# A change to a kernel

A Trainium2 kernel in Tile. Each change is traced through the code before it is run; then its result is given, and at the end why.

## The inputs

From the reference program:

~~~python
D_MODEL = 1024
BATCH = 1
SEQ = 512
DEPTH = 1
GRID_W = 64
N_HEADS = 16
HEAD_DIM = D_MODEL // N_HEADS
ATTN_WIDTH = N_HEADS * HEAD_DIM
WIN_ROWS = 8
WIN_COLS = 16
Q_COLS = 16
K_COLS = 32
N_CBLK = GRID_W // Q_COLS
LRU_WIDTH = D_MODEL
LRU_BLOCKS = 16
LRU_BLOCK = LRU_WIDTH // LRU_BLOCKS
LRU_C = 8.0
CONV_W = 4
CONV_LEFT = 2
D_FF = 2816
FFN_RES = 0.5
EPS = 1e-6
IN_WIDTH = 2 * LRU_WIDTH + 3 * ATTN_WIDTH + 2 * D_MODEL
kernel_name = 'hybrid_rglru_natten_macaron_block'
_drawn_inputs = setup_inputs
def setup_inputs(seed: int = 0) -> dict:
    key = jax.random.key(seed)
    ks = jax.random.split(key, 20)
    f32 = jnp.float32
    nrm = lambda k, shape, s: jax.random.normal(k, shape, f32) * s
    u = jax.random.uniform(ks[10], (DEPTH, 2, LRU_WIDTH), f32, minval=0.9, maxval=0.999)
    sg = u ** (1.0 / LRU_C)
    lru_lambda = jnp.log(sg) - jnp.log1p(-sg)
    return {
        'x': jax.random.normal(ks[0], (BATCH, SEQ, D_MODEL), f32),
        'norm_ffn1': 1.0 + nrm(ks[1], (DEPTH, D_MODEL), 0.02),
        'w_ffn1_gu': nrm(ks[2], (DEPTH, D_MODEL, 2 * D_FF), D_MODEL ** -0.5),
        'w_ffn1_down': nrm(ks[3], (DEPTH, D_FF, D_MODEL), D_FF ** -0.5),
        'norm_mix': 1.0 + nrm(ks[4], (DEPTH, D_MODEL), 0.02),
        'w_in': nrm(ks[5], (DEPTH, D_MODEL, IN_WIDTH), D_MODEL ** -0.5),
        'conv_w': nrm(ks[6], (DEPTH, CONV_W, LRU_WIDTH), CONV_W ** -0.5),
        'conv_b': nrm(ks[7], (DEPTH, LRU_WIDTH), 0.01),
        'lru_w_gates': nrm(ks[8], (DEPTH, 2, 2, LRU_BLOCKS, LRU_BLOCK, LRU_BLOCK), LRU_BLOCK ** -0.5),
        'lru_b_gates': nrm(ks[9], (DEPTH, 2, 2, LRU_WIDTH), 0.1),
        'lru_lambda': lru_lambda,
        'q_norm': 1.0 + nrm(ks[11], (DEPTH, HEAD_DIM), 0.02),
        'k_norm': 1.0 + nrm(ks[12], (DEPTH, HEAD_DIM), 0.02),
        'rel_pos_bias': nrm(ks[13], (DEPTH, N_HEADS, 2 * WIN_ROWS - 1, 2 * WIN_COLS - 1), 0.1),
        'w_out': nrm(ks[14], (DEPTH, D_MODEL, D_MODEL), D_MODEL ** -0.5),
        'norm_ffn2': 1.0 + nrm(ks[15], (DEPTH, D_MODEL), 0.02),
        'w_ffn2_gu': nrm(ks[16], (DEPTH, D_MODEL, 2 * D_FF), D_MODEL ** -0.5),
        'w_ffn2_down': nrm(ks[17], (DEPTH, D_FF, D_MODEL), D_FF ** -0.5),
    }
def setup_inputs(seed=0):
    import zlib
    import numpy as np
    out = dict(_drawn_inputs(seed))
    spreads = {}
    factors = {'norm_ffn1': 5.866,
     'norm_mix': 6.441,
     'lru_b_gates': 4.611,
     'q_norm': 8.0,
     'k_norm': 8.0,
     'rel_pos_bias': 26.106,
     'norm_ffn2': 24.843,
     'conv_b': 5.657}
    for name, (base, spread) in spreads.items():
        noise = np.random.default_rng([zlib.crc32(name.encode()), seed]).standard_normal(out[name].shape)
        drawn = base * np.exp(spread * noise) if base else spread * noise
        out[name] = __import__('jax').numpy.asarray(drawn.astype(out[name].dtype))
    for name, factor in factors.items():
        out[name] = (out[name] * factor).astype(out[name].dtype)
    return out
~~~

## The kernel

This version passes the check below. Parts that the changes do not touch are left out, as marked.

~~~python
from contextlib import ExitStack, nullcontext
import numpy as np
import concourse.bass as bass
import concourse.tile as tile
from concourse import mybir
from concourse._compat import with_exitstack
from concourse.masks import make_identity
F32 = mybir.dt.float32
F32R = mybir.dt.float32r
AF = mybir.ActivationFunctionType
ALU = mybir.AluOpType
PSUM = bass.MemoryType.PSUM
AX = mybir.AxisListType
P = 128
T = 512
D = 1024
KT = D // P
DFF = 2816
FT = DFF // P
NH = 16
HD = 64
EPS = 1e-6
ROWS, GW = 8, 64
NCB, QC = 4, 16
KSTART = [0, 8, 24, 40]
BIAS = [slice(0, 192), slice(192, 448), slice(192, 448), slice(448, 640)]
EDGE = {0: (((0, 1), (1, 0)), 2), 3: (((2, 1), (1, 2)), 0)}
G = 8 * ROWS
SSTART = {0: 0, 3: 32}
CONV_W = 4
C_G1, C_GM, C_G2 = 0, 8, 16
C_CW, C_CB = 24, 56
C_BG = 64
C_LAM = 96
C_QN, C_KN = 112, 113
NSMALL = 114
LEAD_W = {0: 1, 1: 1, 2: 2, 4: 4}
NLEAD = 6
NPLAIN = 4, 0
DTAIL = 3
EHALF = 5
AHEAD = 4
NWARM = 8
GB_BATCH = (range(0, 4), range(4, 6), range(6, 7), range(7, 8))
ATT_LAG = 2, 2
LRU_PLAN = [
    ("root", range(4), range(39, 47)),
    ("scan", range(4), (42, 43, 44, 46, 47, 48, 49, 50)),
    ("cut", range(8), (0, 3, 8, 13, 18, 23, 41, 45)),
    ("fetch", range(8), (0, 4, 9, 14, 19, 24, 44, 48)),
    ("gates", range(8), (2, 7, 12, 17, 22, 27, 47, 51)),
    ("decay", range(4), range(29, 37)),
# ... lines 53 to 61 left out
RATE = {
# ... lines 63 to 68 left out
def block_kernel(ctx: ExitStack, tc, a, out):
    nc = tc.nc
    const = ctx.enter_context(tc.tile_pool(name="const", bufs=1))
    wpool = ctx.enter_context(tc.tile_pool(name="wpool", bufs=3))
    xpool = ctx.enter_context(tc.tile_pool(name="xpool", bufs=1))
    big = ctx.enter_context(tc.tile_pool(name="big", bufs=1))
    tiny = ctx.enter_context(tc.tile_pool(name="tiny", bufs=2))
    acc = ctx.enter_context(tc.tile_pool(name="acc", bufs=4, space=PSUM))
    aux = ctx.enter_context(tc.tile_pool(name="aux", bufs=4, space=PSUM))
    dram = ctx.enter_context(tc.tile_pool(name="dram", bufs=1, space=bass.MemoryType.DRAM))
    uid = [0]
    mark = {}
    def nm(s):
        uid[0] += 1
        return f"{s}_{uid[0]}"
    NBIG = 43
    def big_t(dt=F32, shape=(P, T), n="b"):
        return big.tile(list(shape), dt, tag="big", bufs=NBIG, name=nm(n))
    def pair_t():
        return big.tile([P, 2, T], F32, tag="pair", bufs=4, name=nm("pair"))
    def acc_t():
        return acc.tile([P, T], F32, tag="acc", name=nm("acc"))
    def aux_t():
        return aux.tile([P, T], F32, tag="aux", name=nm("aux"))
    small = const.tile([P, NSMALL], F32, name="small")
    nc.scalar.dma_start(small, a["small"])
    xd = dram.tile([KT, P, T], F32, name="xd")
    vd = [dram.tile([ROWS, GW, T], F32, name=nm("vd")) for _ in range(2)]
    xres = [None] * KT
    ident = const.tile([P, P], F32, name="ident")
    make_identity(nc, ident)
    ones = const.tile([P, P], F32, name="ones")
    nc.vector.memset(ones, 1.0)
    for _ in range(NWARM):
        nc.tensor.matmul(aux_t()[:, :P], ones, ones, start=True, stop=True)
    warm = const.tile([P, 1], F32, name="warm")
    nc.scalar.activation(warm, ones[:, 0:1], AF.Sqrt)
    def split(raw, H, L, act=True):
        if act:
            nc.scalar.activation(H, raw, AF.Copy)
        else:
            nc.vector.tensor_copy(H, raw)
        return nc.vector.tensor_tensor(L, raw, H.bitcast(F32), ALU.subtract)
    nld = [0]
    def raw_t():
        return wpool.tile([P, 1024], F32, tag="wraw", bufs=3, name=nm("wraw"))
    def hl_t():
        return (wpool.tile([P, 1024], F32R, tag="wh", bufs=4, name=nm("wh")),
                wpool.tile([P, 1024], F32R, tag="wl", bufs=4, name=nm("wl")))
    def load_w(src, n, act=True):
        raw = raw_t()
        H, L = hl_t()
        s = slice(0, n)
        ld = nc.sync.dma_start(raw[:, s], src[:, s])
        if nld[0] < 8:
            tc.keep_in_program_order(ld)
        nld[0] += 1
        with tc.high_priority():
            split(raw[:, s], H[:, s], L[:, s], act)
        return H, L
    def mm3(ps, wh, wl, xh, xl, first, last, skip=False):
        nc.tensor.matmul(ps, wh, xh, start=first, stop=False, skip_group_check=skip)
        nc.tensor.matmul(ps, wh, xl, start=False, stop=False, skip_group_check=skip)
        mark["mm"] = nc.tensor.matmul(ps, wl, xh, start=False, stop=last, skip_group_check=skip)
    def feat_chunk(src, nk, xh, xl, ps, k0, ktot, act=True, mid=None):
        H, L = load_w(src, nk * P, act)
        for k in range(nk):
            s = slice(k * P, (k + 1) * P)
            kk = k0 + k
            mm3(ps, H[:, s], L[:, s], xh[kk], xl[kk], kk == 0, kk == ktot - 1)
            if mid is not None and k == nk // 2 - 1:
                weave(mid)
    def make_xg(gcol, tag):
        xh, xl = [], []
        for k in range(KT):
            xh.append(xpool.tile([P, T], F32R, tag=f"xh{k}", name=nm("xh")))
            xl.append(xpool.tile([P, T], F32R, tag=f"xl{k}", name=nm("xl")))
        ssum = xpool.tile([P, T], F32, tag="ssum", name=nm("ssum"))
        def one(k):
            g = small[:, gcol + k : gcol + k + 1]
            x = xres[k]
            nc.scalar.activation(xh[k], x, AF.Copy, scale=g)
            return nc.vector.scalar_tensor_tensor(xl[k], x, g, xh[k].bitcast(F32), ALU.mult, ALU.subtract)
        def square(k):
            x = xres[k]
            if k == 0:
                nc.scalar.activation(ssum, x, AF.Square)
            else:
                sq = big_t(n="xsq")
                nc.scalar.activation(sq, x, AF.Square)
                nc.vector.tensor_tensor(ssum, ssum, sq, ALU.add)
        return xh, xl, ssum, one, square
    def rstd(ssum, lead=False):
        rcol, vx = rcol_of(ssum, lead)
        return spread(rcol), rcol, vx
    def rcol_of(ssum, lead=False, prev=None):
        pc = aux_t()
        vx = tiny.tile([P, NCB], F32, tag="vx", name=nm("vx"))
        if lead:
            for j in range(NCB):
                nc.tensor.matmul(pc[:, j : j + 1], ssum[:, j * P : (j + 1) * P], ones[:, 0:1], start=True, stop=True)
            nc.vector.tensor_scalar(vx, pc[:, 0:NCB], 1.0 / D, EPS, ALU.mult, ALU.add)
        else:
            for j in range(NCB):
                mm = nc.tensor.transpose(pc[:, j * P : (j + 1) * P], ssum[:, j * P : (j + 1) * P], ident)
                if prev is not None:
                    after(mm, prev)
            nc.vector.reduce_sum(vx, pc.rearrange("p (j f) -> p j f", j=NCB), axis=AX.X)
            nc.vector.tensor_scalar(vx, vx, 1.0 / D, EPS, ALU.mult, ALU.add)
        rcol = tiny.tile([P, NCB], F32, tag="rcol", name=nm("rcol"))
# ... lines 179 to 181 left out
    def spread(rcol, r=None, prev=None):
        ps = aux_t()
        for j in range(NCB):
            mm = nc.tensor.transpose(ps[:, j * P : (j + 1) * P], rcol[:, j : j + 1].to_broadcast([P, P]), ident)
            if prev is not None:
                after(mm, prev)
        if r is None:
            r = xpool.tile([P, T], F32, tag="rstd", name=nm("rstd"))
        nc.scalar.activation(r, ps, AF.Copy)
        return r
    def after(i, prev, sync=False):
        i, prev = getattr(i, "ins", i), getattr(prev, "ins", prev)
        tc.add_manual_dep(i, prev.name, mybir.DependencyInfo(
            mybir.DependencyClass.Sync if sync else mybir.DependencyClass.NoSync, mybir.DependencyReason.DATA), reason="order")
    def hold(i):
        after(i, mark["mm"])
        return i
    def sub(out_, in0, in1, neg=False):
        if neg:
            nc.vector.scalar_tensor_tensor(out_, in0, -1.0, in1, ALU.mult, ALU.subtract)
        else:
            nc.vector.tensor_tensor(out_, in0, in1, ALU.subtract)
    FORMS = "s1", "s2", "s4", "s3"
    def make_forms(xg):
        half = T // 2
        F, S = {}, {n: [] for n in FORMS}
        def raw(n, k):
            if k % 2 == 0:
                F[n, k // 2] = big_t(n=n, shape=(P, 2, half))
            x1, x2 = xg[k], xg[k + 4]
            f = F[n, k // 2][:, k % 2]
            if n == "s1":
                sub(f, x2[:, half:], x1[:, half:])
            elif n == "s2":
                sub(f, F["s1", k // 2][:, k % 2], x1[:, :half], True)
            elif n == "s4":
                sub(f, F["s2", k // 2][:, k % 2], x2[:, :half], True)
            else:
                sub(f, x1[:, :half], x1[:, half:])
        def cut(n):
            H, L = (big_t(F32R, n=n, shape=(P, 2, half)) for _ in range(2))
            mark["cut", n] = split(F[n, len(S[n]) // 2], H, L)
            S[n] += [(H[:, i], L[:, i]) for i in range(2)]
        return S, raw, cut
    def strassen(src, units, A, r, hs, ahead, late=None):
        half = T // 2
        prev = {}
        line, in_line = [], late is not None
        view = lambda t: t.rearrange("p (m t) -> p m t", m=2)
        def product(ps, w, form, first, last):
            H, L = w
            for m in range(2):
                o = ps[:, m * half : (m + 1) * half]
                for k in range(4):
                    c = slice((m * 4 + k) * P, (m * 4 + k + 1) * P)
                    xh_, xl_ = A[form][k]
                    for w_, x_ in ((H, xh_), (H, xl_), (L, xh_)):
                        mm = nc.tensor.matmul(
                            o, w_[:, c], x_, start=first and m + k == 0 and w_ is H and x_ is xh_,
                            stop=m + k == 4 and w_ is L, skip_group_check=True)
                        if line:
                            after(mm, line.pop())
            if in_line:
                line.append(mm)
        def operand(raw, form=None):
            w = hl_t()
            with tc.high_priority():
                lo = split(raw, *w)
            if form is not None:
                after(lo, mark["cut", form])
            return w
        def gate(t, tok):
            rr = r[:, tok].unsqueeze(1).to_broadcast([P, 2, half])
            s_ = big_t(n="s")
            nc.vector.tensor_tensor(view(s_), view(t), rr, ALU.mult)
            nc.scalar.activation(s_, s_, AF.Silu)
            return s_
        def put(u, s_, t, tok):
            for m in range(2):
                c = slice(m * half, (m + 1) * half)
                mark["h"] = nc.vector.tensor_tensor(hs[u * 2 + m][:, tok], s_[:, c], t[:, c], ALU.mult)
        def last_product(p):
            product(p["Z"], p["w"](), "a22", False, True)
            put(p["u"], gate(p["Z"], slice(half, T)), p["u7"], slice(half, T))
        def begin(u):
            a_ = raw_t()
            nc.sync.dma_start(a_, src[u, 0])
            Z = acc_t()
            product(Z, operand(a_), "a11", True, False)
            p1 = big_t(n="p1")
            with tc.high_priority():
                nc.scalar.activation(p1, Z, AF.Copy)
            return a_, Z, p1
        def add(u, t, i):
            with tc.high_priority():
                nc.gpsimd.dma_start(t, src[u, i], accum_op=ALU.add)
        def after_sum(t, o, form=None):
            with tc.high_priority():
                i = nc.vector.tensor_tensor(t, t, o, ALU.add)
            if form is not None:
                after(i, mark["cut", "s1"])
            return operand(t, form)
        def behind(u, form):
            return form if late is not None and u == 0 else None
        begun = {u: begin(u) for u in range(2)} if late is not None else {}
        first = set(begun)
        for u in range(units):
# ... lines 289 to 296 left out
            for t, i in ((d, 1), (b_, 3), (c, 2)):
                nc.sync.dma_start(t, src[u, i])
            X, Y = acc_t(), aux_t()
            hs += [big_t(n="h") for _ in range(2)]
            last = u == units - 1
            def gate1():
                product(Y, w_c, "a12", True, True)
                nc.vector.tensor_tensor(p1, p1, Y, ALU.add)
                return None if u == 0 and late is not None else gate(p1, slice(0, half))
# ... lines 306 to 335 left out
    def ffn(wgu, ws, wd, xh, xl, S, ssum, plain, res, emit_out, lead=None, end=None):
# ... lines 337 to 378 left out
        def chunk(i):
            if i in pre:
                return pre.pop(i)
            ps = acc_t()
            feat_chunk(wgu[i], KT, xh, xl, ps, 0, KT)
            return ps
# ... lines 385 to 396 left out
        half = T // 2
        quarter = lambda k0, tok: [(xh[k][:, tok], xl[k][:, tok]) for k in range(k0, k0 + 4)]
        A = {"a11": quarter(0, slice(0, half)), "a12": quarter(4, slice(0, half)),
# ... lines 400 to 402 left out
        def ahead(n):
            while len(cuts) < min(n, len(order)):
                qk = order[len(cuts)]
                cuts[qk] = big_t(F32R, n="hh"), big_t(F32R, n="hl")
                split(hs[qk[1]], *cuts[qk])
        if r is None:
            r = xpool.tile([P, T], F32, tag="rstd", name=nm("rstd"))
# ... lines 410 to 413 left out
        for q in range(2):
# ... lines 415 to 422 left out
            def put_in(i, k, last=FT - 1):
                H, L = ws_[k // 2]
                c = slice((k % 2) * T + i * P, (k % 2) * T + (i + 1) * P)
                mm3(ps[i], H[:, c], L[:, c], *cuts[q, k], k == 0, k == last)
            def put_half(o, i, k, tok, first, last):
                H, L = ws_[k // 2]
                c = slice((k % 2) * T + i * P, (k % 2) * T + (i + 1) * P)
                mm3(o, H[:, c], L[:, c], *(t[:, tok] for t in cuts[q, k]), first, last, True)
            for j in range(FT // 2):
# ... lines 432 to 448 left out
        for k in range(FT - 2 * DTAIL, k0):
            put_in(i, k, k0 - 1)
        t, o, p2 = big_t(n="dn"), big_t(n="o"), aux_t()[:, :half]
        t0, t1 = slice(0, half), slice(half, T)
        def scaled(p, tok):
            nc.vector.scalar_tensor_tensor(t[:, tok], p, -0.5, r[:, tok], ALU.mult, ALU.mult)
# ... lines 455 to 468 left out
    def weave(rate):
        for ln, n in rate.items():
            q = lanes[ln]
            due[ln] += n
            while due[ln] >= 1 and q:
                try:
                    next(q[0])
                    due[ln] -= 1
                except StopIteration:
                    q.pop(0)
            if not q:
                due[ln] = 0.0
    def until(ln, done):
        while lanes[ln] and not done():
            weave({ln: 1.0})
    xh, xl, ssum, one, square = make_xg(C_G1, "a")
    def load_pairs():
        for k in range(KT):
            if k % 2 == 0:
                q = pair_t()
            xres[k] = q[:, k % 2]
    load_pairs()
    def scaled(gcol, k):
        t = big_t(n="xg")
        nc.scalar.activation(t, xres[k], AF.Copy, scale=small[:, gcol + k : gcol + k + 1])
        return t
    class Forms:
        def __init__(self, gcol):
            self.gcol, self.xg = gcol, []
            self.S, self.raw, self.cut = make_forms(self.xg)
        def tile(self, k):
            self.xg.append(scaled(self.gcol, k))
            if k >= KT // 2:
                for n in FORMS:
                    self.raw(n, k - KT // 2)
        def finish(self):
            for n in FORMS:
                self.cut(n)
    forms = Forms(C_G1)
    def lead_step(k):
        square(k)
        forms.tile(k)
    def lead(k):
        tc.keep_in_program_order(nc.sync.dma_start(xres[k], a["x"][k]))
    nxt = {}
    def out1(m, ps):
        if not nxt:
            nxt["v"] = make_xg(C_GM, "b")
        nc.vector.tensor_tensor(xres[m], ps, xres[m], ALU.add)
        nxt["v"][3](m)
        nxt["v"][4](m)
        nc.sync.dma_start(xd[m], xres[m])
    ffn(a["w1gu"], a["w1s"], a["w1d"], xh, xl, forms.S, ssum, NPLAIN[0], lambda m: a["x"][m], out1,
        (lead, one, lead_step, lambda: (forms.finish(), forms.finish())))
    xh, xl, ssum = nxt["v"][:3]
    lam = small[:, C_LAM : C_LAM + 16]
    nlam = const.tile([P, 16], F32, name="nlam")
    after(nc.vector.tensor_scalar(nlam, lam, -1.0, None, ALU.mult), mark["h"])
    ab = const.tile([P, 16], F32, name="ab")
    nc.vector.tensor_tensor(ab, lam, nlam, ALU.max)
    ex = const.tile([P, 16], F32, name="ex")
    nc.scalar.activation(ex, ab, AF.Exp, scale=-1.0)
    z = const.tile([P, 16], F32, name="z")
    nc.vector.tensor_scalar(z, ex, 2.0, None, ALU.add)
    nc.vector.reciprocal(z, z)
    nc.vector.tensor_tensor(z, z, ex, ALU.mult)
    z2 = const.tile([P, 16], F32, name="z2")
    nc.vector.tensor_tensor(z2, z, z, ALU.mult)
    pol = const.tile([P, 16], F32, name="pol")
    nc.vector.memset(pol, 1.0 / 17)
    for d in (15, 13, 11, 9, 7, 5, 3, 1):
        nc.vector.tensor_tensor(pol, pol, z2, ALU.mult)
        nc.vector.tensor_scalar(pol, pol, 1.0 / d, None, ALU.add)
    nc.vector.tensor_tensor(pol, pol, z, ALU.mult)
    sp = const.tile([P, 16], F32, name="sp")
    nc.vector.tensor_scalar(sp, nlam, 0.0, None, ALU.max)
    nc.vector.scalar_tensor_tensor(sp, pol, 2.0, sp, ALU.mult, ALU.add)
    sp4 = const.tile([P, 16], F32, name="sp4")
    nc.vector.tensor_scalar(sp4, sp, 4.0, None, ALU.mult)
    sn8 = const.tile([P, 16], F32, name="sn8")
    nc.vector.tensor_scalar(sn8, sp, -8.0, None, ALU.mult)
    gq8 = const.tile([P, 1], F32, name="gq8")
    nc.vector.tensor_scalar(gq8, small[:, C_QN : C_QN + 1], HD**-0.5, None, ALU.mult)
    gk = small[:, C_KN : C_KN + 1]
    state = {}
    def perm(ap):
        return ap.rearrange("p (r j c) -> p j r c", r=ROWS, j=NCB)
    def blk(ap):
        return ap.rearrange("p (j r c) -> p j r c", r=ROWS, j=NCB)
    xc = [None] * KT
    def conv(f, ps, r):
        xp = big.tile([P, T + 4], F32, tag="xp", bufs=2, name=nm("xp"))
        nc.gpsimd.memset(xp[:, 0:2], 0.0)
        nc.gpsimd.memset(xp[:, T + 2 : T + 4], 0.0)
        with tc.high_priority():
            nc.vector.tensor_tensor(perm(xp[:, 2 : T + 2]), blk(ps), blk(r), ALU.mult)
        y = big_t(n="xc")
        w = lambda k: small[:, C_CW + f * 4 + k : C_CW + f * 4 + k + 1]
        nc.scalar.activation(y, xp[:, 0:T], AF.Identity, scale=w(0), bias=small[:, C_CB + f : C_CB + f + 1])
        for k in range(1, CONV_W):
            mark["xr"] = nc.vector.scalar_tensor_tensor(y, xp[:, k : k + T], w(k), y, ALU.mult, ALU.add)
        xc[f] = y
    def lru():
        got, evicted, cuts, wts, fwd = {}, [], {}, {}, {}
        run = [None, None, None]
        def act(kind, i):
            hold(i)
            if kind == "tanh":
                kind = "exp" if run[0] == "sqrt" else run[0]
            if kind != run[0]:
                run[0], run[2] = kind, run[1]
            if run[2] is not None:
                after(i, run[2])
            run[1] = i
        def fetch(f):
            wts[f] = load_w(a["wgate"][f], 2 * P)
        def cut(f):
            cuts[f] = big_t(F32R, n="ch"), big_t(F32R, n="cl")
            split(xc[f], *cuts[f])
        def gates(f):
            ps = [[aux_t() for _ in range(2)] for _ in range(2)]
            W, X = wts.pop(f), cuts.pop(f)
            mm = None
            for d in range(2):
                c = slice(d * P, (d + 1) * P)
                for w, x in ((0, 1), (1, 0), (0, 0)):
                    for b in range(2):
                        o = slice(b * HD, (b + 1) * HD)
                        prev, mm = mm, nc.tensor.matmul(
                            ps[d][b], W[w][o, c], X[x][o], start=x == 1, stop=w + x == 0)
                        if prev is not None:
# ... lines 600 to 602 left out
            for d in range(2):
                q = C_BG + f * 4 + d * 2
                both = pair_t()
                for b in range(2):
                    i = nc.scalar.activation(both[:, b], ps[d][b], AF.Sigmoid, bias=small[:, q + b : q + b + 1])
                    act("sigmoid", i)
                evicted.append(i)
                r, ix = (big_t(n="gate") for _ in range(2))
                for g, t in enumerate((r, ix)):
                    for b in range(2):
                        nc.gpsimd.dma_start(t[b * HD : (b + 1) * HD], both[g * HD : (g + 1) * HD, b])
                got[f, d] = r, ix
        def use(f, d):
            r, ix = got[f, d]
            hold(nc.vector.tensor_tensor(ix, ix, xc[f], ALU.mult))
            th = big_t(n="th")
            act("tanh", nc.scalar.activation(th, r, AF.Tanh, scale=sp4[:, f * 2 + d : f * 2 + d + 1]))
            got[f, d] = r, ix, th
        def decay(f, d):
            r, ix, _ = got[f, d]
            act("exp", nc.scalar.activation(r, r, AF.Exp, scale=sn8[:, f * 2 + d : f * 2 + d + 1]))
            nc.vector.scalar_tensor_tensor(ix, r, 1.0, ix, ALU.add, ALU.mult)
        def root(f, d):
            _, ix, th = got[f, d]
            act("sqrt", nc.scalar.activation(th, th, AF.Sqrt))
            nc.vector.tensor_tensor(ix, ix, th, ALU.mult)
        def scan(f, d):
            av, ix, th = got.pop((f, d))
            if d == 0:
                fwd[f] = th
                i = hold(nc.vector.tensor_tensor_scan(th, av, ix, 0.0, ALU.mult, ALU.add))
            else:
                i = hold(nc.vector.tensor_tensor_scan(th[:, ::-1], av[:, ::-1], ix[:, ::-1], 0.0, ALU.mult, ALU.add))
            if "kl" in mark:
                after(i, mark["kl"])
            if d == 1:
                nc.vector.tensor_tensor(fwd[f], fwd[f], th, ALU.add)
                A[f] = fwd[f]
        plan = {}
        for fn, fs, steps in LRU_PLAN:
# ... lines 643 to 646 left out
        for step in range(max(plan) + 1):
            for fn, u in plan.get(step, []):
                do[fn](*(u if isinstance(u, tuple) else (u,)))
            yield
    A = [None] * KT
    rb = None
    for f in range(KT):
        ps = acc_t()
        feat_chunk(a["wxr"][f], KT, xh, xl, ps, 0, KT)
        if f == 0:
            rb, rcol, vx = rstd(ssum)
            epsv = const.tile([P, NCB], F32, name="epsv")
# ... lines 659 to 663 left out
    V = {}
    def tok_group(w, hf):
        pss = [acc_t() for _ in range(NCB)]
        for kp in range(4):
            H, L = load_w(a["wqkv"][w * 2 + hf, kp], 1024)
            for j in range(NCB):
                tj = slice(j * P, (j + 1) * P)
                for k in range(2):
                    kk = kp * 2 + k
                    s = slice(k * T, (k + 1) * T)
                    nc.tensor.matmul(pss[j], xh[kk][:, tj], H[:, s], start=kk == 0, stop=False)
                    nc.tensor.matmul(pss[j], xl[kk][:, tj], H[:, s], start=False, stop=False)
                    mark["mm"] = nc.tensor.matmul(pss[j], xh[kk][:, tj], L[:, s], start=False, stop=kk == KT - 1)
            if kp < 3:
                weave(RATE[phase[0]])
        return pss
    def qk_raw(w, hf, st):
        raws = []
        for ps in tok_group(w, hf):
            t = big_t(n="qk")
            with tc.high_priority():
                copy = nc.scalar.activation(t, ps, AF.Copy)
            raws.append(t)
        for j, t in enumerate(raws):
            sq = big_t(n="sq")
            after(nc.scalar.activation(sq, t, AF.Square), copy)
            nc.vector.reduce_sum(st[:, w, j, :], sq.rearrange("p (h d) -> p h d", d=HD), axis=AX.X)
        weave(RATE[phase[0]])
        return raws
    def v_get(hf):
        for j, ps in enumerate(tok_group(2, hf)):
# ... lines 695 to 697 left out
            V[hf, 2 * j] = t
        for j in range(NCB):
            nc.gpsimd.dma_start(vd[hf][:, j * QC : (j + 1) * QC, :], V[hf, 2 * j])
        for j in range(3):
            t = big_t(n="vs")
            nc.gpsimd.dma_start(t, vd[hf][:, j * QC + 8 : j * QC + 24, :])
            V[hf, 2 * j + 1] = t
        for n, (own, single) in EDGE.items():
            ta, te = big_t(n="va"), big_t(n="ve")
            nc.gpsimd.memset(te, 0.0)
            for h in range(2):
                for t, half, g in ((ta, 0, own[h][0]), (ta, 1, own[h][1]), (te, h, single)):
                    c = KSTART[n] + g * 8
                    nc.gpsimd.dma_start(
                        t[half * HD : (half + 1) * HD].rearrange("p (f h d) -> p f h d", h=2, d=HD)[:, :, h],
                        vd[hf][:, c : c + 8, :].rearrange("r c (f h d) -> r c f h d", h=2, d=HD)[:, :, :, h])
            V[hf, "own", n], V[hf, "single", n] = ta, te
        weave(RATE[phase[0]])
    bms = {}
    def bias(g):
        for hp in range(2):
            bms[g, hp] = tiny.tile([P, 640], F32, tag="bm", bufs=4, name=nm("bm"))
            ld = nc.gpsimd.dma_start(bms[g, hp], a["rpb"][g * 2 + hp])
            if g == 0:
                after(ld, mark["xr"])
    def heads(hf, raws, st):
        rq = tiny.tile([P, 2, NCB, 8], F32, tag="rq", name=nm("rq"))
        for w in range(2):
            for j in range(NCB):
                hold(nc.vector.tensor_scalar(rq[:, w, j, :], st[:, w, j, :], 1.0 / HD, epsv[:, j : j + 1],
                                             ALU.mult, ALU.add))
        hold(nc.scalar.activation(rq, rq, AF.Sqrt))
        nc.vector.reciprocal(rq, rq)
        yield
        for w in range(2):
            for j in range(NCB):
                t = raws[w][j].rearrange("p (h d) -> p h d", d=HD)
                hold(nc.vector.tensor_tensor(t, t, rq[:, w, j, :].unsqueeze(2).to_broadcast([P, 8, HD]), ALU.mult))
            yield
        qk, rss, soft, PTs = {}, {}, {}, {}
        def start(fi):
            fs = slice(fi * P, (fi + 1) * P)
            pq, pk = aux_t(), aux_t()
            for j in range(NCB):
                hold(nc.tensor.transpose(pq[:, j * P : (j + 1) * P], raws[0][j][:, fs], ident))
            for j in range(NCB):
                hold(nc.tensor.transpose(perm(pk)[:, j], raws[1][j][:, fs], ident))
            rev = lambda t: t.rearrange("p (j t) -> p j t", j=NCB)[:, :, ::-1]
            fwd = lambda t: t.rearrange("p (j t) -> p j t", j=NCB)
            qh, ql, kh, kl = (big_t(F32R, n=n) for n in ("qh", "ql", "kh", "kl"))
            nc.scalar.activation(rev(qh), fwd(pq), AF.Copy, scale=gq8)
            with tc.high_priority():
                nc.vector.scalar_tensor_tensor(rev(ql), fwd(pq), gq8, rev(qh.bitcast(F32)), ALU.mult, ALU.subtract)
            nc.scalar.activation(kh, pk, AF.Copy, scale=gk)
            with tc.high_priority():
                mark["kl"] = nc.vector.scalar_tensor_tensor(kl, pk, gk, kh.bitcast(F32), ALU.mult, ALU.subtract)
            grid = lambda t: t.rearrange("p (r c) -> p r c", r=ROWS)
            qk[fi] = qh, ql, grid(kh), grid(kl)
        def scores(fi, n2s):
            qh, ql, kh, kl = qk[fi]
            if 0 in n2s:
                rss[fi] = tiny.tile([P, 2, NCB], F32, tag="rs", name=nm("rs"))
            rs = rss[fi]
            pss = {n2: [aux_t() if n2 == n2s[0] else acc_t() for _ in range(2)] for n2 in n2s}
            for n in [n2 * 2 + i for n2 in n2s for i in range(2)]:
                ps, i = pss[n // 2], n % 2
                if n in EDGE:
                    keys = lambda t: t[:, :, SSTART[n] : SSTART[n] + 2 * QC].rearrange("p r (g c) -> p g r c", c=8)
                else:
                    keys = lambda t: t[:, :, KSTART[n] : KSTART[n] + 2 * QC].rearrange("p r (h c) -> p h r c", h=2)
                cs = slice(i * 256, (i + 1) * 256)
                for q_, k_ in ((qh, kl), (qh, kh), (ql, kh)):
                    for hp in (1, 0):
                        o = slice(hp * HD, (hp + 1) * HD)
                        mm = hold(nc.tensor.matmul(
                            ps[hp][:, cs], q_[o, n * P : (n + 1) * P], keys(k_[o]),
                            start=k_ is kl, stop=q_ is ql))
            for n2 in n2s:
                soft[fi, n2] = big_t(n="p"), big_t(n="p")
            for n2, hp in [(n2, hp) for n2 in n2s for hp in range(2)]:
                ps = pss[n2]
                bm = bms[hf * 4 + fi, hp]
                so = big_t(n="so")
                nmx = tiny.tile([P, 2], F32, tag="nmx", bufs=4, name=nm("nmx"))
                parts = []
                for i in range(2):
                    n = n2 * 2 + i
                    w = BIAS[n].stop - BIAS[n].start
                    pt = soft[fi, n2][n not in EDGE][:, hp * w : (hp + 1) * w]
                    parts.append(pt)
                    so_ = so[:, i * 256 : i * 256 + w]
                    o = i * 256 + (ROWS * (KSTART[n] - SSTART[n]) if n in EDGE else 0)
                    with tc.high_priority():
                        nc.vector.tensor_tensor_reduce(
                            so_, ps[hp][:, o : o + w], bm[:, BIAS[n]],
                            -1.0, 3.0e38, ALU.add, ALU.min, nmx[:, i : i + 1])
                    if n in EDGE and hp == (n == 0):
                        pt, so_ = (t.rearrange("p (g k) -> p g k", k=G) for t in (pt, so_))
                        pt = pt[:, ::-1]
                    nc.scalar.activation(pt, so_, AF.Exp, scale=-1.0, bias=nmx[:, i : i + 1],
                                         accum_out=rs[:, hp, n : n + 1])
                nc.vector.reciprocal(rs[:, hp, n2 * 2 : n2 * 2 + 2], rs[:, hp, n2 * 2 : n2 * 2 + 2])
                for i, pt in enumerate(parts):
                    n = n2 * 2 + i
                    nc.vector.tensor_scalar(pt, pt, rs[:, hp, n : n + 1], None, ALU.mult)
            return mm
        def ship(fi, n2):
            outer, inner = soft.pop((fi, n2))
            t = big.tile([P, NCB, 7, 32], F32, tag="pt", bufs=2, name=nm("pt"))
            sub = lambda b, n: b[:, : n * P].rearrange("p (q c i) -> p q c i", q=n, i=32)
            to = t.rearrange("p c q i -> p q c i")
            nc.vector.transpose(to[:, 4:], sub(outer, 3))
            nc.vector.transpose(to[:, :4], sub(inner, 4))
            d = dram.tile([P, NCB, 7 * 32], F32, tag="pd", bufs=4, name=nm("pd"))
            nc.gpsimd.dma_start(d, t.rearrange("p c q i -> p c (q i)"))
            PT = big.tile([P, NCB, 7, 32], F32, tag="PT", bufs=4, name=nm("PT"))
            for j in range(4):
                q = slice(j * 32, (j + 1) * 32)
                nc.gpsimd.dma_start(PT[:, j].rearrange("p q i -> p (q i)"), d[q].rearrange("i c x -> c i x"))
            PTs[fi, n2] = PT.rearrange("p a q i -> p q a i")
        def apply(fi, behind=None):
            pv = aux_t()
            for n in range(NCB):
                PT = PTs[fi, n // 2]
                for half in range(2):
                    if n in EDGE:
                        vt = V[hf, "single" if half else "own", n]
                    else:
                        vt = V[hf, (KSTART[n] + half * QC) // 8]
                    for h2 in range(2):
                        q = 4 + (1 if half else h2 * 2) if n in EDGE else h2 * 2 + half
                        mm = nc.tensor.matmul(
                            pv[h2 * HD : (h2 + 1) * HD, n * P : (n + 1) * P],
                            vt[:, (fi * 2 + h2) * HD : (fi * 2 + h2 + 1) * HD],
                            PT[:, q],
                            start=half == 0, stop=half == 1)
                        if behind is not None:
                            after(mm, behind)
                            behind = None
            at = big_t(n="att")
            with tc.high_priority():
                nc.scalar.activation(
                    at.rearrange("p (j t) -> p j t", j=NCB), pv.rearrange("p (j t) -> p j t", j=NCB)[:, :, ::-1], AF.Copy)
            att[hf * 4 + fi] = at
        units = [(fi, (n2,)) for fi in range(4) for n2 in range(2)] if hf == 0 else [(fi, (0, 1)) for fi in range(4)]
        start(0)
        yield
        LC = ATT_LAG[hf]
        for i in range(len(units) + LC):
            behind = None
            if i < len(units):
                fi, n2s = units[i]
                behind = scores(fi, n2s)
            if i >= LC and 1 in units[i - LC][1]:
                apply(units[i - LC][0], behind)
            if i < len(units):
                for n2 in n2s:
                    ship(fi, n2)
                if 0 in n2s:
                    if fi < 3:
                        start(fi + 1)
                    if hf * 4 + fi + 1 < KT:
                        bias(hf * 4 + fi + 1)
            yield
            if phase[0] == "g":
                yield
                yield
    att = [None] * KT
    phase = ["t0"]
    bias(0)
    for hf in range(2):
        st = tiny.tile([P, 2, NCB, 8], F32, tag="st", name=nm("st"))
        raws = [qk_raw(0, hf, st), qk_raw(1, hf, st)]
        v_get(hf)
        lanes["att"].append(heads(hf, raws, st))
        phase[0] = "t1" if hf == 0 else "g"
    def gates(w, fs, fn, scale=1.0):
        q = [pair_t() for _ in range((len(fs) + 1) // 2)]
        for i, f in enumerate(fs):
            ps = acc_t()
            feat_chunk(a["wg3"][w * KT + f], KT, xh, xl, ps, 0, KT, f % 2 == 0, RATE[phase[0]])
            with tc.high_priority():
                nc.vector.tensor_tensor(q[i // 2][:, i % 2], ps, rb, ALU.mult)
            weave(RATE[phase[0]])
        for i, t in enumerate(q):
            n = min(2, len(fs) - 2 * i)
            nc.scalar.activation(t[:, :n], t[:, :n], fn, scale=scale)
        return [(f, q[i // 2][:, i % 2]) for i, f in enumerate(fs)]
    for w, fn, scale in ((0, AF.Gelu_apprx_tanh, 1.0), (1, AF.Tanh, 0.5)):
        for fs in (range(0, 4), range(4, 8)):
            for f, t in gates(w, fs, fn, scale):
                until("lru", lambda: A[f] is not None)
                if w == 0:
                    o = big_t(n="A")
                    nc.vector.tensor_tensor(blk(o), blk(t), perm(A[f]), ALU.mult)
                    A[f] = o
                else:
                    nc.vector.scalar_tensor_tensor(A[f], t, 1.0, A[f], ALU.add, ALU.mult)
    yh, yl = [], []
    for fs in GB_BATCH:
        for f, t in gates(2, fs, AF.Tanh, 0.5):
            until("att", lambda: att[f] is not None)
            nc.vector.scalar_tensor_tensor(t, t, 1.0, att[f], ALU.add, ALU.mult)
            nc.vector.tensor_tensor(t, t, A[f], ALU.add)
            H = big_t(F32R, n="yh")
            L = big_t(F32R, n="yl")
            split(t, H, L)
            yh.append(H)
            yl.append(L)
    until("att", lambda: False)
    nxt = {}
    load_pairs()
    forms = Forms(C_G2)
    for m in range(KT):
        nc.sync.dma_start(xres[m], xd[m])
        ps = acc_t()
        feat_chunk(a["wout"][m], KT, yh, yl, ps, 0, KT)
        if not nxt:
            nxt["v"] = make_xg(C_G2, "c")
        with tc.high_priority() if m == KT - 1 else nullcontext():
            nc.vector.scalar_tensor_tensor(xres[m], ps, 0.5, xres[m], ALU.mult, ALU.add)
            nxt["v"][3](m)
            forms.tile(m)
            if m in (5, 7):
                forms.finish()
        nxt["v"][4](m)
        nc.sync.dma_start(xd[m], xres[m])
    xh, xl, ssum = nxt["v"][:3]
    def out2(m, ps):
        o = big_t(n="o")
        nc.vector.tensor_tensor(o, ps, xres[m], ALU.add)
        nc.sync.dma_start(out[m], o)
    ffn(None, a["w2s"], a["w2d"], xh, xl, forms.S, ssum, NPLAIN[1], lambda m: xd[m], out2,
        end=lambda tok, o: nc.sync.dma_start(out[KT - 1][:, tok], o[:, tok]))
def layouts(inp):
    f = lambda n: np.asarray(inp[n])
    con = np.ascontiguousarray
    o = {}
    x = f("x")[0].reshape(ROWS, NCB, QC, KT, P)
    o["x"] = con(x.transpose(3, 4, 1, 0, 2)).reshape(KT, P, T)
    def feat(w):
        k, n = w.shape
        return con(w.reshape(k // P, P, n // P, P).transpose(2, 1, 0, 3)).reshape(n // P, P, k)
    for i in (1, 2):
# ... lines 942 to 957 left out
    o["wgate"] = con(wg.reshape(2, 2, KT, 2, 64, 64).transpose(2, 3, 4, 0, 1, 5)).reshape(KT, P, 4 * 64)
    col = lambda v: np.asarray(v).reshape(-1, KT, P).transpose(2, 1, 0).reshape(P, -1)
    bg = f("lru_b_gates")[0].reshape(2, 2, KT, 2, 64).transpose(1, 4, 2, 0, 3).reshape(P, 4 * KT)
    o["small"] = con(np.concatenate([
# ... lines 962 to 964 left out
        np.tile(f("q_norm")[0], 2)[:, None], np.tile(f("k_norm")[0], 2)[:, None]], 1))
# ... lines 966 to 980 left out
def kernel(**inputs):
# ... lines 982 to 985 left out
    aps = {
        n: nc.dram_tensor(n, v.shape, mybir.dt.from_np(v.dtype), kind="ExternalInput").ap()
        for n, v in arrays.items()
    }
    out = nc.dram_tensor("out", (KT, P, T), F32, kind="ExternalOutput").ap()
# ... lines 991 to 996 left out
~~~

## The check

Each version is built for the chip and then run in the instruction-level simulator with its race detector on. The run must end, and the outputs must be finite and agree with the reference within bounds. A version can fail by a data race, a semaphore race, a deadlock, NaN or inf, wrong values, a read of memory that it has not written, or a refusal by the build. The simulator fills memory that was never written with NaN and refuses most reads of bytes that still belong to an earlier tile. Tile gives a tile its slot at its first write; tiles of one tag take their slots in the order in which the code first writes them, while other ready work may be reordered; a deadlock over slots is found when the kernel is built. The race detector takes semaphore waits and drains, with what follows from them, as order. Queue order serves between TensorE's matmuls and transposes, except in the row-tile case below; on another engine it does not order a compute instruction's write after an earlier compute instruction's read, whatever the distance. It also counts as data races, when nothing orders them, two engines on one PSUM bank and 32-partition quadrant, reads included; two matmuls from different row tiles of one tiling mode into one bank and quadrant; and two Pool instructions in which different Q7 cores both read or both write the same 16 partitions, the cores being counted from each operand's start partition. A wait on an engine's compute instruction covers its earlier compute instructions. Most reads of SBUF or PSUM bytes last written under another tensor's name are refused, padding included.

## Change 1, to the kernel above

~~~diff
--- before.py
+++ after.py
@@ -81,7 +81,10 @@
     def nm(s):
         uid[0] += 1
         return f"{s}_{uid[0]}"
-    NBIG = 43
+    NBIG = 37
+    side = [None]
+    def side_pool(name):
+        return tc.tile_pool(name=name, bufs=1)
     def big_t(dt=F32, shape=(P, T), n="b"):
         return big.tile(list(shape), dt, tag="big", bufs=NBIG, name=nm(n))
     def pair_t():
@@ -219,7 +222,7 @@
             else:
                 sub(f, x1[:, :half], x1[:, half:])
         def cut(n):
-            H, L = (big_t(F32R, n=n, shape=(P, 2, half)) for _ in range(2))
+            H, L = (side[0].tile([P, 2, half], F32R, tag="form", bufs=16, name=nm(n)) for _ in range(2))
             mark["cut", n] = split(F[n, len(S[n]) // 2], H, L)
             S[n] += [(H[:, i], L[:, i]) for i in range(2)]
         return S, raw, cut
@@ -504,6 +507,8 @@
         def finish(self):
             for n in FORMS:
                 self.cut(n)
+    phase_pool = side_pool("side1")
+    side[0] = phase_pool.__enter__()
     forms = Forms(C_G1)
     def lead_step(k):
         square(k)
@@ -521,6 +526,9 @@
     ffn(a["w1gu"], a["w1s"], a["w1d"], xh, xl, forms.S, ssum, NPLAIN[0], lambda m: a["x"][m], out1,
         (lead, one, lead_step, lambda: (forms.finish(), forms.finish())))
     xh, xl, ssum = nxt["v"][:3]
+    phase_pool.__exit__(None, None, None)
+    phase_pool = side_pool("side2")
+    side[0] = phase_pool.__enter__()
     lam = small[:, C_LAM : C_LAM + 16]
     nlam = const.tile([P, 16], F32, name="nlam")
     after(nc.vector.tensor_scalar(nlam, lam, -1.0, None, ALU.mult), mark["h"])
@@ -549,7 +557,7 @@
     nc.vector.tensor_scalar(sn8, sp, -8.0, None, ALU.mult)
     gq8 = const.tile([P, 1], F32, name="gq8")
     nc.vector.tensor_scalar(gq8, small[:, C_QN : C_QN + 1], HD**-0.5, None, ALU.mult)
-    gk = small[:, C_KN : C_KN + 1]
+    nc.vector.tensor_tensor(gq8, gq8, small[:, C_KN : C_KN + 1], ALU.mult)
     state = {}
     def perm(ap):
         return ap.rearrange("p (r j c) -> p j r c", r=ROWS, j=NCB)
@@ -721,6 +729,7 @@
             if g == 0:
                 after(ld, mark["xr"])
     def heads(hf, raws, st):
+        X, qd = {}, {}
         rq = tiny.tile([P, 2, NCB, 8], F32, tag="rq", name=nm("rq"))
         for w in range(2):
             for j in range(NCB):
@@ -733,24 +742,32 @@
             for j in range(NCB):
                 t = raws[w][j].rearrange("p (h d) -> p h d", d=HD)
                 hold(nc.vector.tensor_tensor(t, t, rq[:, w, j, :].unsqueeze(2).to_broadcast([P, 8, HD]), ALU.mult))
+                t2 = big_t(n="qkt")
+                nc.vector.transpose(
+                    t2.rearrange("p (c f i) -> p f c i", c=NCB, i=32), raws[w][j].rearrange("p (f c i) -> p f c i", c=NCB, i=32))
+                d = dram.tile([P, NCB, P], F32, tag="qd", bufs=8, name=nm("qd"))
+                nc.gpsimd.dma_start(d, t2.rearrange("p (c x) -> p c x", c=NCB))
+                qd[w, j] = d
+            yield
+        for w in range(2):
+            X[w] = side[0].tile([P, NCB, NCB, P], F32, tag="X", bufs=2, name=nm("X"))
+            for j in range(NCB):
+                for ab in range(NCB):
+                    nc.gpsimd.dma_start(X[w][:, j, ab], qd[w, j][ab * 32 : (ab + 1) * 32].rearrange("i c x -> c i x"))
             yield
         qk, rss, soft, PTs = {}, {}, {}, {}
         def start(fi):
-            fs = slice(fi * P, (fi + 1) * P)
-            pq, pk = aux_t(), aux_t()
-            for j in range(NCB):
-                hold(nc.tensor.transpose(pq[:, j * P : (j + 1) * P], raws[0][j][:, fs], ident))
-            for j in range(NCB):
-                hold(nc.tensor.transpose(perm(pk)[:, j], raws[1][j][:, fs], ident))
-            rev = lambda t: t.rearrange("p (j t) -> p j t", j=NCB)[:, :, ::-1]
-            fwd = lambda t: t.rearrange("p (j t) -> p j t", j=NCB)
+            xq, xk = (X[w].rearrange("p j a (f i) -> p j a f i", i=32)[:, :, :, fi] for w in range(2))
+            rev = lambda t: t.rearrange("p (j t) -> p j t", j=NCB)[:, :, ::-1].rearrange("p j (a i) -> p j a i", i=32)
+            rows = lambda t: t.rearrange("p (a r j c) -> p j a r c", a=NCB, r=2, j=NCB)
+            xk = xk.rearrange("p j a (r c) -> p j a r c", r=2)
             qh, ql, kh, kl = (big_t(F32R, n=n) for n in ("qh", "ql", "kh", "kl"))
-            nc.scalar.activation(rev(qh), fwd(pq), AF.Copy, scale=gq8)
+            hold(nc.scalar.activation(rev(qh), xq, AF.Copy, scale=gq8))
             with tc.high_priority():
-                nc.vector.scalar_tensor_tensor(rev(ql), fwd(pq), gq8, rev(qh.bitcast(F32)), ALU.mult, ALU.subtract)
-            nc.scalar.activation(kh, pk, AF.Copy, scale=gk)
+                nc.vector.scalar_tensor_tensor(rev(ql), xq, gq8, rev(qh.bitcast(F32)), ALU.mult, ALU.subtract)
+            hold(nc.scalar.activation(rows(kh), xk, AF.Copy))
             with tc.high_priority():
-                mark["kl"] = nc.vector.scalar_tensor_tensor(kl, pk, gk, kh.bitcast(F32), ALU.mult, ALU.subtract)
+                mark["kl"] = nc.vector.tensor_tensor(rows(kl), xk, rows(kh.bitcast(F32)), ALU.subtract)
             grid = lambda t: t.rearrange("p (r c) -> p r c", r=ROWS)
             qk[fi] = qh, ql, grid(kh), grid(kl)
         def scores(fi, n2s):
@@ -803,14 +820,14 @@
             return mm
         def ship(fi, n2):
             outer, inner = soft.pop((fi, n2))
-            t = big.tile([P, NCB, 7, 32], F32, tag="pt", bufs=2, name=nm("pt"))
+            t = side[0].tile([P, NCB, 7, 32], F32, tag="pt", bufs=1, name=nm("pt"))
             sub = lambda b, n: b[:, : n * P].rearrange("p (q c i) -> p q c i", q=n, i=32)
             to = t.rearrange("p c q i -> p q c i")
             nc.vector.transpose(to[:, 4:], sub(outer, 3))
             nc.vector.transpose(to[:, :4], sub(inner, 4))
             d = dram.tile([P, NCB, 7 * 32], F32, tag="pd", bufs=4, name=nm("pd"))
             nc.gpsimd.dma_start(d, t.rearrange("p c q i -> p c (q i)"))
-            PT = big.tile([P, NCB, 7, 32], F32, tag="PT", bufs=4, name=nm("PT"))
+            PT = side[0].tile([P, NCB, 7, 32], F32, tag="PT", bufs=4, name=nm("PT"))
             for j in range(4):
                 q = slice(j * 32, (j + 1) * 32)
                 nc.gpsimd.dma_start(PT[:, j].rearrange("p q i -> p (q i)"), d[q].rearrange("i c x -> c i x"))
@@ -907,6 +924,8 @@
     until("att", lambda: False)
     nxt = {}
     load_pairs()
+    phase_pool.__exit__(None, None, None)
+    side[0] = ctx.enter_context(side_pool("side3"))
     forms = Forms(C_G2)
     for m in range(KT):
         nc.sync.dma_start(xres[m], xd[m])
~~~

### Trace

1. The hunks, in order.
   - `NBIG` goes from 43 to 37, and `side`/`side_pool` are added.
   - `cut` takes H and L from `side[0]`, tag "form", 16 slots of 2 KiB.
   - "side1" is entered before `Forms(C_G1)`. It is exited after the first ffn, when "side2" is entered.
   - `gk` goes; `gq8` is multiplied in place by the k_norm column.
   - `heads` writes `t2` (tag big) by VectorE transpose, stores it to DRAM `qd` (`bufs=8`), and loads `X` (tag X, 2 slots of 8 KiB).
   - `start` reads X in place of the PSUM tiles `pq` and `pk`; its TensorE transposes go.
   - `pt` (now 1 slot) and `PT` (4 slots) move to `side[0]`.
   - "side2" is exited and "side3" entered before `Forms(C_G2)`.

2. Space, per partition. Old `big`: 43·2048 = 88064, xp 2·2080 = 4160 (2064 padded), pair 16384, pt 7168, PT 14336; sum 130112. New `big`: 75776 + 4160 + 16384 = 96320. side1 and side3 hold 16·2048 = 32768. side2 holds X 16384 + pt 3584 + PT 14336 = 34304. The new peak is 130624, up 512 bytes. wpool is 12288 + 16384 + 16384 = 45056. xpool is 32768 + 4096 = 36864. tiny: bm 10240, rq 512, st 512, vx 64, rcol 64, rs 64, nmx 128; 11584. const: small 480, ident 512, ones 512, warm 32, nine columns 576, gq8 32, epsv 32; 2176. Total 226304, against 225792 before and 224 KiB = 229376 active. The Trainium skill gives about 208 KiB usable after a descriptor scratch of 16 KiB; the old total already exceeds that and is built, so the builder's reserve is smaller here. The 512-byte growth leaves 3072 bytes below the active size; the exact reserve is not printed, so a small risk remains.

3. Do the side pools nest? Every other pool is entered at the top of the function. "side1" is the newest when exited, "side2" likewise, and "side3" goes to `ctx`. `forms.finish` runs inside the first ffn, before side1's exit; generators from `heads` run only after side2 is entered, and `until("att", lambda: False)` drains that lane before side2's exit. Each `side[0]` use meets a live pool.

4. Form slots. `Forms` has four names in `FORMS` and `finish` is called twice, so 4·2·2 = 16 tiles. All 16 slots fit one phase, with no reuse inside it. This closes.

5. The transpose, by index. `raws[w][j]` is [128 tokens, 512], feature f·128 + c·32 + i. The output view of `t2` is "p (c f i) -> p f c i". Each 32x32 block gives t2[a·32+i, c·128 + f·32 + t] = raw[a·32+t, f·128 + c·32 + i]. The store writes d[p, c, x] with x = f·32+t. The load `qd[w, j][ab * 32 : (ab + 1) * 32].rearrange("i c x -> c i x")` has shape 4, 32, 128 into 128 partitions by 128, so partition c·32+i gets feature c·32+i of every f. For j=0, ab=0 this fills tokens 0..31; for j=3, ab=3, tokens 96..127. X is fully written before `start`, all 32 loads being made before it. The destination partition walks through dim 0 only; the blocked source is DRAM.

6. Reading q. `xq` is X[p, j, a, fi·32+i], token a·32+i of block j. `rev` gives qh[j·128 + 127 − (a·32+i)], the same reversal as before. For fi=0, j=0, a=0, i=0 the target is column 127; for j=3, a=3, i=31 it is column 384. Values agree.

7. Reading k. `x.transpose(3, 4, 1, 0, 2)` puts tokens in (j, r, c) order, so block token a·32+i is row 2a + i//16, column i%16. `rows` addresses kh at a·128 + r·64 + j·16 + c, which is (2a+r)·64 + j·16 + c, the old `perm(pk)` place. For a=3, r=1, j=3, c=15 this is 511; coverage is complete.

8. Is the 4-free-dim pattern of `rows` and `xk` legal in `nc.vector.tensor_tensor`? The Trainium skill's scalar-operand page names a two-tensor layout with three 3-D patterns. `rows` has steps 128, 64 for a, r, and 128 = 2·64, so they join into eight steps of 64. `xk` has steps 16, 1 for r, c, which join into a run of 32. Each operand alone is expressible in three dimensions. Whether the builder joins them is not printed. This is the one operand question that stays open; the ScalarE Copy shares the shape.

9. Does the folded scale change the scores? Old: Σ (q·gq8)(k·gk) over features. New: Σ (q·gq8·gk) k. Both scales are per feature on the partition, the same 64 values tiled twice, so the product is equal up to rounding. `gq8` is written in place before any `start`, and its writer and readers are under one name.

10. Removed waits. The held PE transposes go, and `hold` is now on both activations; LRU ordering through `mark["kl"]` still has a writer. `ql` and `kl` read `qh` and `kh`, and Tile orders those as tile accesses. The aux tag loses two tiles per `start`; no PSUM bank gains an accessor.

11. Tiles of X, qd, pt. hf 0 writes two X tiles, hf 1 two more; the third waits for `start(3)` of hf 0. The "att" lane runs its generators one after another, so that reader is earlier in program order. qd: 8 per half. pt with one slot: the second `ship` waits for the store of the first, which depends on nothing later. No cycle.

12. Does 37 starve tag big? In the ffn phases 16 form tiles leave the tag, so 37 replaces 27 effective slots there; in the wout phase yh/yl 16, xg 8, raw forms 8 give 32. In attention the eight `raws` used to live until `start(3)` and now end at their transposes, saving 8 against 6 lost, with one transient `t2`. During the last gates, roughly yh/yl 8, A 4, att 1, V 11, qk 4 to 8 and soft 4 stay within 37. Before `heads` begins, V 11, raws 8 and xc 8 are 27, leaving 10 for LRU tiles; `RATE` and part of the plan are left out, so this peak cannot be counted. A build-time slot deadlock stays possible, not shown.

13. Weighing. No data race, unwritten read or wrong index follows from the printed lines. The riskiest new access is X read through `xq` and `xk`; the index match of steps 5 to 7 and the full loads before `start` close its values. What remains are the dimension merge of step 8, the space margin and the unprinted LRU peak. The forecast is that the version passes.

Verdict before the run: it passes the check (chance of passing: 66 in 100).

### Result

The version deadlocked.

~~~text
DeadlockException: Deadlock detected!
Tile bm_999_5664 (needed by I-5665, InstDMACopy from kernel.py::728) is waiting for a slot of tag 'bm' of pool 'tiny' (bufs=4); all of that tag's slots are held by bm_710_4225, bm_711_4227, bm_953_5467, bm_954_5469.
Tile wh_797_4657 (needed by I-4660, InstActivation from kernel.py::111) is waiting for a slot of tag 'wh' of pool 'wpool' (bufs=4); all of that tag's slots are held by wh_773_4487, wh_777_4524, wh_781_4561, wh_786_4604.
Tile wraw_821_4752 (needed by I-4755, InstDMACopy from kernel.py::125) is waiting for a slot of tag 'wraw' of pool 'wpool' (bufs=3); all of that tag's slots are held by wraw_796_4656, wraw_815_4711, wraw_818_4743.
Tile qk_760_4452 (needed by I-4453, InstActivation from kernel.py::693) is waiting for a slot of tag 'big' of pool 'big' (bufs=37); all of that tag's slots are held by gate_615_3816, gate_616_3817, gate_618_3825, gate_619_3826, gate_636_3900, gate_637_3901, gate_639_3909, gate_640_3910, gate_663_4024, gate_664_4025, gate_666_4033, gate_667_4034, gate_692_4154, gate_693_4155, gate_695_4163, gate_696_4164, gate_725_4283, gate_726_4284, gate_728_4292, gate_729_4293, gate_745_4363, gate_746_4364, gate_748_4372, gate_749_4373, qk_758_4448, qk_759_4450, th_668_4040, th_677_4087, th_697_4170, th_700_ [cut]
Tile acc_770_4484 (needed by I-4504, InstMatmult from kernel.py::682) is waiting for a slot of tag 'acc' of pool 'acc' (bufs=4); all of that tag's slots are held by acc_715_4232, acc_716_4233, acc_768_4482, acc_769_4483.
If the tiles on a line above must be live at the same time, raise bufs= for their tag or give some of them another tag.
  line 1010, in kernel: with tile.TileContext(nc) as tc:
~~~

## Trying a fix

Step 12 names this risk. All 37 slots of tag `big` are held, by 24 `gate` tiles, two `qk` tiles, `th` tiles and others cut off, when `qk_760` needs one. `NBIG = 37` set it off. Smaller side pools can return the slots, with X's eight blocks in `big`.

~~~diff
--- before.py
+++ after.py
@@ -82,5 +82,5 @@
         uid[0] += 1
         return f"{s}_{uid[0]}"
-    NBIG = 37
+    NBIG = 44
     side = [None]
     def side_pool(name):
@@ -223,5 +223,6 @@
                 sub(f, x1[:, :half], x1[:, half:])
         def cut(n):
-            H, L = (side[0].tile([P, 2, half], F32R, tag="form", bufs=16, name=nm(n)) for _ in range(2))
+            H = side[0].tile([P, 2, half], F32R, tag="form", bufs=8, name=nm(n))
+            L = big_t(F32R, n=n, shape=(P, 2, half))
             mark["cut", n] = split(F[n, len(S[n]) // 2], H, L)
             S[n] += [(H[:, i], L[:, i]) for i in range(2)]
@@ -751,22 +752,25 @@
             yield
         for w in range(2):
-            X[w] = side[0].tile([P, NCB, NCB, P], F32, tag="X", bufs=2, name=nm("X"))
+            X[w] = [big_t(n="X", shape=(P, NCB, P)) for _ in range(NCB)]
             for j in range(NCB):
                 for ab in range(NCB):
-                    nc.gpsimd.dma_start(X[w][:, j, ab], qd[w, j][ab * 32 : (ab + 1) * 32].rearrange("i c x -> c i x"))
-            yield
+                    nc.gpsimd.dma_start(X[w][j][:, ab], qd[w, j][ab * 32 : (ab + 1) * 32].rearrange("i c x -> c i x"))
         qk, rss, soft, PTs = {}, {}, {}, {}
         def start(fi):
-            xq, xk = (X[w].rearrange("p j a (f i) -> p j a f i", i=32)[:, :, :, fi] for w in range(2))
+            xq, xk = ([t.rearrange("p a (f i) -> p a f i", i=32)[:, :, fi] for t in X[w]] for w in range(2))
             rev = lambda t: t.rearrange("p (j t) -> p j t", j=NCB)[:, :, ::-1].rearrange("p j (a i) -> p j a i", i=32)
             rows = lambda t: t.rearrange("p (a r j c) -> p j a r c", a=NCB, r=2, j=NCB)
-            xk = xk.rearrange("p j a (r c) -> p j a r c", r=2)
+            xk = [t.rearrange("p a (r c) -> p a r c", r=2) for t in xk]
             qh, ql, kh, kl = (big_t(F32R, n=n) for n in ("qh", "ql", "kh", "kl"))
-            hold(nc.scalar.activation(rev(qh), xq, AF.Copy, scale=gq8))
-            with tc.high_priority():
-                nc.vector.scalar_tensor_tensor(rev(ql), xq, gq8, rev(qh.bitcast(F32)), ALU.mult, ALU.subtract)
-            hold(nc.scalar.activation(rows(kh), xk, AF.Copy))
-            with tc.high_priority():
-                mark["kl"] = nc.vector.tensor_tensor(rows(kl), xk, rows(kh.bitcast(F32)), ALU.subtract)
+            for j in range(NCB):
+                hold(nc.scalar.activation(rev(qh)[:, j], xq[j], AF.Copy, scale=gq8))
+                with tc.high_priority():
+                    nc.vector.scalar_tensor_tensor(
+                        rev(ql)[:, j], xq[j], gq8, rev(qh.bitcast(F32))[:, j], ALU.mult, ALU.subtract)
+            for j in range(NCB):
+                hold(nc.scalar.activation(rows(kh)[:, j], xk[j], AF.Copy))
+                with tc.high_priority():
+                    mark["kl"] = nc.vector.tensor_tensor(
+                        rows(kl)[:, j], xk[j], rows(kh.bitcast(F32))[:, j], ALU.subtract)
             grid = lambda t: t.rearrange("p (r c) -> p r c", r=ROWS)
             qk[fi] = qh, ql, grid(kh), grid(kl)
~~~

Eight X tiles replace the eight raws in `big`; only one `t2` comes on top of the old demand of at most 43, so 44 slots should serve. Dropping the yield after each X load keeps the old pace of the lane. Side pools shrink to 16384 and 17920 bytes, and the total becomes 224256, below the old 225792. The forms' L tiles take eight slots where sixteen went before. The untried pool reuse and the strided views remain risks. Chance of passing: 74 in 100.

The patched version passed the check.

The run confirms that 44 slots, with half the form tiles and the X blocks in `big`, end the deadlock; it was not run on a chip. The patch cures the fault for the check. It gives up X in its side pool, eight side slots for forms and the yields between X loads. That the dropped yields were needed is not proven.

## Why change 1 failed

The rule is the slot statement under "The check": a tile gets its slot at its first write, and tiles of one tag are first written in the order in which the code writes them. A gate tile keeps its slot until `scan` reads it, and `LRU_PLAN` puts the first printed scan at 42, after six gates steps. Before the change the larger `NBIG = 43` left room for the raws over those tiles. The message shows the likely closing of the circle: `acc_715` and `acc_716` stay held while the copy into `qk_760` waits, later matmuls wait for `acc` slots, and `hold` puts each scan behind the last matmul traced before it. Where the scans fall among those matmuls rests on `RATE` and on lines of the plan that are left out.

On a chip. The build stops while the instructions are being ordered, so no program exists and nothing reaches a chip.

The trace in hindsight. Step 12 named the right tag and a possible deadlock, but left "this peak cannot be counted" and step 13 forecast a pass. The printed rows for "gates" and "scan" in `LRU_PLAN` already show that the gate tiles of features 0 to 3 outlive the gates step of feature 5. The scans of features 4 and 5 are in left-out lines; that their tiles are held too is seen from the 24 `gate` tiles of the message.

It chose a moment with "V 11, raws 8 and xc 8", while the jam comes at the third tile of the first q group, before any V tile is written. It also set a saving of eight `raws` against the loss of six slots, and that saving only starts at the transposes inside `heads`, too late for this moment.

Step 11's "No cycle" covered only X, qd and pt, not the big tag. Step 8's doubt was not what stopped the build; the patched version splits these operands by block, so the runs do not settle it. Step 2's sum of 226304 was not what stopped the build either.

To carry over. When a change lowers `bufs` of a shared tag, count the tiles of that tag live at each new write, using the release points (here `scan`), and give no credit for savings that begin only later.
